# Second norm, router logits order and the on-chip gather of rows for experts 0 and 1

A Trainium2 kernel in raw Bass, reviewed for correctness before it was run.

## The reference

~~~python
import jax, jax.numpy as jnp
from jax import lax
import numpy as np
D_MODEL = 1024
BATCH = 1
SEQ = 256
DEPTH = 1
DEC_BATCH = 8
DEC_SEQ = 8
PAST_LEN = 2048
PAGE_SIZE = 128
W_LRU = D_MODEL
N_LRU_BLOCKS = 8
LRU_BLOCK = W_LRU // N_LRU_BLOCKS
CONV_WIDTH = 4
LRU_C = 8.0
RWKV_HEAD = 64
N_RWKV_HEADS = D_MODEL // RWKV_HEAD
W_RWKV = N_RWKV_HEADS * RWKV_HEAD
LORA_W = 64
LORA_A = 64
LORA_G = 160
RWKV_COLS = 3 * W_RWKV + LORA_W + LORA_A + LORA_G
GN_EPS = 64e-5
IN_COLS = 2 * W_LRU + RWKV_COLS + 2 * D_MODEL
N_GROUPS = 4
EXPERTS_PER_GROUP = 8
N_EXPERTS = N_GROUPS * EXPERTS_PER_GROUP
D_EXPERT = 256
TOP_K_INNER = 2
NORM_EPS = 1e-6
kernel_name = 'hawk_rwkv7_hier_moe_step'
def _rmsnorm(x, gain):
    xf = x.astype(jnp.float32)
    return xf * lax.rsqrt(jnp.mean(xf * xf, axis=-1, keepdims=True) + NORM_EPS) * gain
def _causal_conv(xa, buf, w, b):
    T = xa.shape[1]
    xp = jnp.concatenate([buf.astype(jnp.float32), xa.astype(jnp.float32)], axis=1)
    out = b + sum(w[j] * xp[:, j:j + T] for j in range(CONV_WIDTH))
    return out, xp[:, T:]
def _lin_combine(left, right):
    a_l, b_l = left
    a_r, b_r = right
    return a_l * a_r, a_r * b_l + b_r
def _rglru(x, h0, wx, bx, wa, ba, a_param, reset_first):
    B, T, _ = x.shape
    x = x.astype(jnp.float32)
    xb = x.reshape(B, T, N_LRU_BLOCKS, LRU_BLOCK)
    gate_x = jax.nn.sigmoid(jnp.einsum('btnd,nde->btne', xb, wx).reshape(B, T, W_LRU) + bx)
    gate_a = jax.nn.sigmoid(jnp.einsum('btnd,nde->btne', xb, wa).reshape(B, T, W_LRU) + ba)
    log_a = LRU_C * gate_a * jax.nn.log_sigmoid(a_param)
    a = jnp.exp(log_a)
    mult = jnp.sqrt(-jnp.expm1(2.0 * log_a))
    if reset_first:
        mult = mult.at[:, 0].set(1.0)
    bterm = x * gate_x * mult
    a_cum, b_cum = lax.associative_scan(_lin_combine, (a, bterm), axis=1)
    h = b_cum + a_cum * h0.astype(jnp.float32)[:, None]
    return h, h[:, -1]
def _wkv_scan(r, decay, k, v, aa, bb, S0):
    def step(S, inp):
        r_t, w_t, k_t, v_t, a_t, b_t = inp
        Sa = jnp.einsum('bhij,bhj->bhi', S, a_t)
        S = S * w_t[:, :, None, :] + Sa[..., None] * b_t[:, :, None, :] + v_t[..., None] * k_t[:, :, None, :]
        y = jnp.einsum('bhij,bhj->bhi', S, r_t)
        return S, y
    xs = tuple(jnp.moveaxis(z, 1, 0) for z in (r, decay, k, v, aa, bb))
    S, ys = lax.scan(step, S0, xs)
    return jnp.moveaxis(ys, 0, 1), S
def _rwkv7(P, prev, S0, mu, w0, w2, a0, a2, g2, k_k, k_a, r_k, ln_w, ln_b):
    B, T, _ = P.shape
    P = P.astype(jnp.float32)
    P_prev = jnp.concatenate([prev.astype(jnp.float32)[:, None], P[:, :-1]], axis=1)
    Pm = P + (P_prev - P) * mu
    c1, c2, c3 = W_RWKV, 2 * W_RWKV, 3 * W_RWKV
    r, k, v, xw, xa, xg = jnp.split(Pm, [c1, c2, c3, c3 + LORA_W, c3 + LORA_W + LORA_A], axis=-1)
    w_log = -jax.nn.softplus(-(w0 + jnp.tanh(xw) @ w2)) - 0.5
    decay = jnp.exp(-jnp.exp(w_log))
    a = jax.nn.sigmoid(a0 + xa @ a2)
    g = jax.nn.sigmoid(xg) @ g2
    hs = (B, T, N_RWKV_HEADS, RWKV_HEAD)
    kk = (k * k_k).reshape(hs)
    kk = kk / jnp.maximum(jnp.sqrt(jnp.sum(kk * kk, axis=-1, keepdims=True)), 1e-12)
    k = k * (1.0 + (a - 1.0) * k_a)
    rh, kh, vh, ah = r.reshape(hs), k.reshape(hs), v.reshape(hs), a.reshape(hs)
    y, S = _wkv_scan(rh, decay.reshape(hs), kh, vh, -kk, kk * ah, S0.astype(jnp.float32))
    mean = jnp.mean(y, axis=-1, keepdims=True)
    var = jnp.mean(jnp.square(y - mean), axis=-1, keepdims=True)
    yn = ((y - mean) * lax.rsqrt(var + GN_EPS)).reshape(B, T, W_RWKV) * ln_w + ln_b
    bonus = jnp.sum(rh * kh * r_k, axis=-1, keepdims=True) * vh
    out = (yn + bonus.reshape(B, T, W_RWKV)) * g
    return out, P[:, -1], S
def _hier_moe(x, rg, rgb, re, reb, wg, wu, wd):
    B, T, D = x.shape
    t = x.reshape(B * T, D)
    pg = jax.nn.softmax((t @ rg + rgb).astype(jnp.float32), axis=-1)
    p_top, g_idx = lax.top_k(pg, 1)
    le = (t @ re + reb).astype(jnp.float32).reshape(-1, N_GROUPS, EXPERTS_PER_GROUP)
    le_g = jnp.take_along_axis(le, g_idx[:, :, None], axis=1)[:, 0]
    q, e_idx = lax.top_k(jax.nn.softmax(le_g, axis=-1), TOP_K_INNER)
    q = q / jnp.sum(q, axis=-1, keepdims=True)
    w_grp = jnp.sum(jax.nn.one_hot(e_idx, EXPERTS_PER_GROUP) * q[..., None], axis=1)
    comb = (jax.nn.one_hot(g_idx[:, 0], N_GROUPS)[:, :, None] * w_grp[:, None, :] * p_top[:, :, None]).reshape(-1, N_EXPERTS)
    h = jax.nn.silu(jnp.einsum('nd,edf->nef', t, wg)) * jnp.einsum('nd,edf->nef', t, wu)
    h = h * comb[:, :, None]
    y = jnp.einsum('nef,efd->nd', h, wd)
    return y.reshape(B, T, D)
def _layer(x, conv_buf, h0, shift_prev, wkv0, reset_first, norm1, w_in, conv_w, conv_b, lru_wx, lru_bx, lru_wa, lru_ba, lru_a_param, rwkv_mu, rwkv_w0, rwkv_w2, rwkv_a0, rwkv_a2, rwkv_g2, rwkv_k_k, rwkv_k_a, rwkv_r_k, rwkv_ln_w, rwkv_ln_b, w_out, norm2, router_group, router_group_b, router_expert, router_expert_b, exp_gate, exp_up, exp_down):
    xn = _rmsnorm(x, norm1)
    proj = xn @ w_in
    s1 = W_LRU
    s2 = 2 * W_LRU
    s3 = s2 + RWKV_COLS
    s4 = s3 + D_MODEL
    lru_x, lru_y, rw, gate_lru, gate_rwkv = jnp.split(proj, [s1, s2, s3, s4], axis=-1)
    xc, new_conv = _causal_conv(lru_x, conv_buf, conv_w, conv_b)
    h, h_last = _rglru(xc, h0, lru_wx, lru_bx, lru_wa, lru_ba, lru_a_param, reset_first)
    out_lru = h * jax.nn.gelu(lru_y)
    out_rwkv, new_shift, new_wkv = _rwkv7(rw, shift_prev, wkv0, rwkv_mu, rwkv_w0, rwkv_w2, rwkv_a0, rwkv_a2, rwkv_g2, rwkv_k_k, rwkv_k_a, rwkv_r_k, rwkv_ln_w, rwkv_ln_b)
    merged = jax.nn.sigmoid(gate_lru) * out_lru + jax.nn.sigmoid(gate_rwkv) * out_rwkv
    x = x + merged @ w_out
    x = x + _hier_moe(_rmsnorm(x, norm2), router_group, router_group_b, router_expert, router_expert_b, exp_gate, exp_up, exp_down)
    return x, new_conv, h_last, new_shift, new_wkv
def setup_inputs(seed: int = 0) -> dict:
    key = jax.random.key(seed)
    ks = iter(jax.random.split(key, 64))
    f32 = jnp.float32
    def nrm(shape, scale):
        return scale * jax.random.normal(next(ks), shape, f32)
    def uni(shape, lo, hi):
        return jax.random.uniform(next(ks), shape, f32, lo, hi)
    L = DEPTH
    a_lru = uni((L, W_LRU), 0.9, 0.999) ** (1.0 / LRU_C)
    return {
        'x_prompt': nrm((BATCH, SEQ, D_MODEL), 1.0),
        'x_sample': nrm((DEC_BATCH, DEC_SEQ, D_MODEL), 1.0),
        'state_conv': nrm((L, DEC_BATCH, CONV_WIDTH - 1, W_LRU), 1.0),
        'state_lru': nrm((L, DEC_BATCH, W_LRU), 0.5),
        'state_shift': nrm((L, DEC_BATCH, RWKV_COLS), 1.0),
        'state_wkv': nrm((L, DEC_BATCH, N_RWKV_HEADS, RWKV_HEAD, RWKV_HEAD), 0.3),
        'norm1': 1.0 + nrm((L, D_MODEL), 0.05),
        'w_in': nrm((L, D_MODEL, IN_COLS), D_MODEL ** -0.5),
        'conv_w': nrm((L, CONV_WIDTH, W_LRU), CONV_WIDTH ** -0.5),
        'conv_b': nrm((L, W_LRU), 0.02),
        'lru_wx': nrm((L, N_LRU_BLOCKS, LRU_BLOCK, LRU_BLOCK), LRU_BLOCK ** -0.5),
        'lru_bx': nrm((L, W_LRU), 0.02),
        'lru_wa': nrm((L, N_LRU_BLOCKS, LRU_BLOCK, LRU_BLOCK), LRU_BLOCK ** -0.5),
        'lru_ba': nrm((L, W_LRU), 0.02),
        'lru_a_param': jnp.log(a_lru) - jnp.log1p(-a_lru),
        'rwkv_mu': uni((L, RWKV_COLS), 0.0, 1.0),
        'rwkv_w0': uni((L, W_RWKV), -6.0, 1.0),
        'rwkv_w2': nrm((L, LORA_W, W_RWKV), 0.5 * LORA_W ** -0.5),
        'rwkv_a0': nrm((L, W_RWKV), 0.1),
        'rwkv_a2': nrm((L, LORA_A, W_RWKV), 0.5 * LORA_A ** -0.5),
        'rwkv_g2': nrm((L, LORA_G, W_RWKV), LORA_G ** -0.5),
        'rwkv_k_k': 0.85 + nrm((L, W_RWKV), 0.05),
        'rwkv_k_a': 1.0 + nrm((L, W_RWKV), 0.05),
        'rwkv_r_k': nrm((L, N_RWKV_HEADS, RWKV_HEAD), 0.1),
        'rwkv_ln_w': 1.0 + nrm((L, W_RWKV), 0.05),
        'rwkv_ln_b': nrm((L, W_RWKV), 0.02),
        'w_out': nrm((L, D_MODEL, D_MODEL), D_MODEL ** -0.5),
        'norm2': 1.0 + nrm((L, D_MODEL), 0.05),
        'router_group': nrm((L, D_MODEL, N_GROUPS), D_MODEL ** -0.5),
        'router_group_b': nrm((L, N_GROUPS), 0.01),
        'router_expert': nrm((L, D_MODEL, N_EXPERTS), D_MODEL ** -0.5),
        'router_expert_b': nrm((L, N_EXPERTS), 0.01),
        'exp_gate': nrm((L, N_EXPERTS, D_MODEL, D_EXPERT), D_MODEL ** -0.5),
        'exp_up': nrm((L, N_EXPERTS, D_MODEL, D_EXPERT), D_MODEL ** -0.5),
        'exp_down': nrm((L, N_EXPERTS, D_EXPERT, D_MODEL), D_EXPERT ** -0.5),
        'final_norm': 1.0 + nrm((D_MODEL,), 0.05),
    }
def reference(x_prompt, x_sample, state_conv, state_lru, state_shift, state_wkv, norm1, w_in, conv_w, conv_b, lru_wx, lru_bx, lru_wa, lru_ba, lru_a_param, rwkv_mu, rwkv_w0, rwkv_w2, rwkv_a0, rwkv_a2, rwkv_g2, rwkv_k_k, rwkv_k_a, rwkv_r_k, rwkv_ln_w, rwkv_ln_b, w_out, norm2, router_group, router_group_b, router_expert, router_expert_b, exp_gate, exp_up, exp_down, final_norm):
    f32 = jnp.float32
    hp = x_prompt
    hs = x_sample
    conv_p, lru_p, shift_p, wkv_p = [], [], [], []
    conv_s, lru_s, shift_s, wkv_s = [], [], [], []
    for l in range(DEPTH):
        lp = (norm1[l], w_in[l], conv_w[l], conv_b[l], lru_wx[l], lru_bx[l], lru_wa[l], lru_ba[l], lru_a_param[l], rwkv_mu[l], rwkv_w0[l], rwkv_w2[l], rwkv_a0[l], rwkv_a2[l], rwkv_g2[l], rwkv_k_k[l], rwkv_k_a[l], rwkv_r_k[l], rwkv_ln_w[l], rwkv_ln_b[l], w_out[l], norm2[l], router_group[l], router_group_b[l], router_expert[l], router_expert_b[l], exp_gate[l], exp_up[l], exp_down[l])
        hp, c, h, s, w = _layer(hp, jnp.zeros((BATCH, CONV_WIDTH - 1, W_LRU), f32), jnp.zeros((BATCH, W_LRU), f32), jnp.zeros((BATCH, RWKV_COLS), f32), jnp.zeros((BATCH, N_RWKV_HEADS, RWKV_HEAD, RWKV_HEAD), f32), True, *lp)
        conv_p.append(c)
        lru_p.append(h)
        shift_p.append(s)
        wkv_p.append(w)
        hs, c, h, s, w = _layer(hs, state_conv[l], state_lru[l], state_shift[l], state_wkv[l], False, *lp)
        conv_s.append(c)
        lru_s.append(h)
        shift_s.append(s)
        wkv_s.append(w)
    y_prompt = _rmsnorm(hp, final_norm)
    y_sample = _rmsnorm(hs, final_norm)
    return (y_prompt, y_sample, jnp.stack(conv_p), jnp.stack(lru_p), jnp.stack(shift_p), jnp.stack(wkv_p), jnp.stack(conv_s), jnp.stack(lru_s), jnp.stack(shift_s), jnp.stack(wkv_s))
_drawn_inputs = setup_inputs
def setup_inputs(seed=0):
    import zlib
    import numpy as np
    out = dict(_drawn_inputs(seed))
    spreads = {}
    factors = {'lru_bx': 8.0,
     'lru_ba': 8.0,
     'router_group_b': 4.088,
     'router_expert_b': 3.698,
     'rwkv_ln_b': 5.541}
    for name, (base, spread) in spreads.items():
        noise = np.random.default_rng([zlib.crc32(name.encode()), seed]).standard_normal(out[name].shape)
        drawn = base * np.exp(spread * noise) if base else spread * noise
        out[name] = __import__('jax').numpy.asarray(drawn.astype(out[name].dtype))
    for name, factor in factors.items():
        out[name] = (out[name] * factor).astype(out[name].dtype)
    return out
~~~

## The kernel before

This version passed the check below.

Parts that the change does not touch are left out, as marked.

~~~python
from contextlib import ExitStack
import concourse.bass as bass
from concourse import mybir
F32 = mybir.dt.float32
I32 = mybir.dt.int32
U32 = mybir.dt.uint32
ALU = mybir.AluOpType
ACT = mybir.ActivationFunctionType
AX = mybir.AxisListType
P = 128
D = 1024
KC = D // P
NPROMPT = 256
NB, TB = 8, 8
NSAMPLE = NB * TB
N = NPROMPT + NSAMPLE
TILES = [(0, 128), (128, 128), (256, 64)]
HEAD = 64
PAIRS = 8
CH = 64
NCH = NPROMPT // CH
BLK = 32
RWKV = 3 * D + 64 + 64 + 160
NMU = 27
GN_EPS = 64e-5
EPS = 1e-6
E_M05 = 0.6065306597126334
NG, NE_G, NE, DE = 4, 8, 32, 256
CAP = 64
NOV = (2 * N) // (CAP + 1)
QROWS = 512
RING = 6
EMPTY = 4096
COL = {"lx": 0, "ly": D, "r": 2 * D, "k": 3 * D, "v": 4 * D, "gl": 2 * D + RWKV, "gr": 3 * D + RWKV}
NEXT = ("zw", "r", "za", "k", "v", "ss", "lx")
TURN = [("ly", "a"), ("zw", "a"), ("za", "a"), ("bon", "a"), ("r", "a"), ("k", "a"), ("v", "a"), ("gl", "a"),
# ... lines 37 to 48 left out
AHEAD = Products([(n, dict(TURN)[n]) for n in ("r", "zw", "za", "k", "v", "ss", "lx")], [])
FULL = Products(TURN, AHEAD.order)
ROWS = [(4 * g, 4 * g + 4) for g in range(6)] + [(24, 26), (26, 27)]
OWN = [x for x in TURN if x[0] not in NEXT]
LAST = Products(OWN[:2] + [(f"rows{g}", "a") for g in range(6)] + OWN[2:3] + [("rows6", "a"), ("rows7", "a")] + OWN[3:], AHEAD.order)
VEC = {"conv_w": 0, "conv_b": 32, "lru_bx": 40, "lru_ba": 48, "a_param": 56, "w0": 64, "a0": 72,
       "k_k": 80, "k_a": 88, "r_k": 96, "ln_w": 104, "ln_b": 112, "norm1": 120}
VECTORS = [("norm1", "norm1"), ("w0", "rwkv_w0"), ("a0", "rwkv_a0"), ("lru_bx", "lru_bx"), ("lru_ba", "lru_ba"),
           ("a_param", "lru_a_param"), ("k_k", "rwkv_k_k"), ("conv_w", "conv_w"), ("conv_b", "conv_b"),
           ("k_a", "rwkv_k_a"), ("r_k", "rwkv_r_k"), ("ln_w", "rwkv_ln_w"), ("ln_b", "rwkv_ln_b")]
CONST = {}
# ... lines 60 to 65 left out
NCONST = _at
NFIRST = CONST["blk"][0]
def make_consts():
# ... lines 69 to 90 left out
    put("m0", np.tile(1.0 - start, (P, 1)))
    put("m1", np.tile(start * 1.0, (P, 1)))
# ... lines 93 to 96 left out
    put("e64", np.tile(np.arange(NE) * CAP + 1, (P, 1)))
    put("g4", np.tile(NG - np.arange(NG), (P, 1)))
    put("g8", np.tile(NE_G - np.arange(NE_G), (P, 1)))
    put("j9", np.tile(np.arange(NOV), (P, 1)))
    put("misc", np.tile([[-0.5 * E_M05, GN_EPS, EPS, 1.0]], (P, 1)))
    put("j64", np.tile(np.arange(CAP) + 1, (P, 1)))
    put("k64", np.tile(np.arange(NE + NOV + 1) * CAP + 0.5, (P, 1)))
# ... lines 104 to 118 left out
DVE_AHEAD = 29
DVE_LRU, DVE_TAIL = 4, 5
DVE_PER = 57
def hawk_rwkv7_moe(nc, a, o):
    ctx = ExitStack()
    with ctx:
        def sb(name, shape, dt=F32):
            return ctx.enter_context(nc.sbuf_tensor(name, shape, dt))
        sems = {}
        def S(name):
            if name not in sems:
                sems[name] = ctx.enter_context(nc.semaphore("s_" + name))
            return sems[name]
        bank = [ctx.enter_context(nc.psum_tensor(f"bank{j}", [P, 512], F32)) for j in range(8)]
# ... lines 133 to 140 left out
        NROWS = NMU + 2 * KC
# ... lines 142 to 206 left out
        X, AK = part(5, BLK), part(5, CH)
        W, W5 = part(5, BLK // 2), part(4, BLK)
        TM = part(960)
        UV = part(10, HEAD)
# ... lines 211 to 260 left out
        ONE_HOT, ON_CHIP = 2, 2
# ... lines 262 to 292 left out
        LAST_OF = {buf(e): e for e in range(NE)}
# ... lines 294 to 316 left out
        OH = [wkv[:, 6656 + 96 * q:6752 + 96 * q].rearrange("p (t g e) -> p t g e", t=3, g=NG) for q in range(2)]
# ... lines 318 to 330 left out
        xn2d = nc.dram_tensor("xn2d", (N, D), F32, kind="Internal").ap()
        ybuf = nc.dram_tensor("ybuf", (2 * QROWS, D), F32, kind="Internal").ap()
# ... lines 333 to 579 left out
        def _(pe):
# ... lines 581 to 595 left out
            def states():
# ... lines 597 to 599 left out
                for c in range(NMU):
                    w = min(P, RWKV - c * P)
                    tr(bank[1][0:w, 8 * c:8 * c + 8], shrows[:, c * P:c * P + w], ident[0:8, 0:8])
                tr(bank[2][:, 256:256 + NMU + KC], murows[0:NMU + KC, :], ident[0:NMU + KC, 0:NMU + KC]).then_inc(S("vecT"), 1)
            pe.wait_ge(S("xnT"), 6)
            for j, (n, w) in enumerate((("lx", 128), ("ly", 128), ("gl", 32))):
# ... lines 606 to 615 left out
            def room(L, i, name):
# ... lines 617 to 620 left out
                if j >= 0:
                    e, n = L.taken(i, j)
                    pe.wait_ge(S("taken_" + e), n)
            def proj(L, i, name, p, k0=0, k1=KC, needs=None):
                if k0 == 0:
                    room(L, i, name)
# ... lines 627 to 645 left out
            def turn(i, first, last):
                L = LAST if last else FULL
# ... lines 648 to 665 left out
                for j in range(2):
# ... lines 667 to 672 left out
                    tr(b[:, 384:512], vm[:, 128 - c0:256 - c0], ident)
                    tr(b[:, 256:384], ar[:, 0, c0:c0 + 128], ident).then_inc(S("tm_ps"), 1)
                def samples():
                    pe.wait_ge(S("am"), i * 3 + 3)
# ... lines 677 to 769 left out
                pe.wait_ge(S("w_gr"), i * 16 + 16)
                def gate(k0, k1, needs=None):
                    for k in range(k0, k1):
                        if needs and k == k1 - 1:
# ... lines 774 to 795 left out
                def from_state(c):
# ... lines 797 to 800 left out
                    mm(bank[6][:, 128 * (c // 2):128 * (c // 2) + 128], pt[:, w:w + 2 * CH], St, start=False, stop=True,
                       skip_group_check=True).then_inc(S("u_ps"), 1)
                    mm(bank[5][:, 128 * c:128 * c + 128], ident, St, start=True, stop=False, skip_group_check=True)
                    mm(bank[3][:, cols], St, ar[:, 1, cols], start=(c == 1), stop=False, skip_group_check=True)
                def to_state(c):
# ... lines 806 to 808 left out
                    mm(bank[5][:, 128 * c:128 * c + 128], TM[:, 384 * j + 128 * e:384 * j + 128 * e + 128],
                       UV[:, n:n + 2, :].rearrange("p h v -> p (h v)"), start=(c == 0), stop=True, skip_group_check=True)                        .then_inc(S("st_ps"), 1)
                def inside(c):
                    j, e = c // 2, c % 2
# ... lines 813 to 839 left out
                q.then_inc(S("y_ps"), 1)
                def lx(k0, k1):
                    for k in range(k0, k1):
                        q = mm(tpbank(L, "lx"), wbuf["lx"][:, k, :], xnT[:, k, :], start=(k == 0), stop=(k == KC - 1))
# ... lines 844 to 880 left out
            turn(PAIRS - 1, False, True)
            def out(t, k0, k1):
                t0, n = TILES[t]
                for k in range(k0, k1):
# ... lines 885 to 895 left out
                if k1 == KC or t == 2:
                    q.then_inc(S("wo_ps"), 1)
            def x2(t):
                n = TILES[t][1]
                pe.wait_ge(S("x1r"), t + 1)
                if t == 2:
                    pe.wait_ge(S("xn2T"), 3)
                    for c in range(4):
                        q = tr(bank[7][:, c * P:c * P + P], x1h[:, c * P:c * P + P], ident)
                    q.then_inc(S("x2T_ps"), 1)
                    return
                for j in range(2):
                    if t:
                        pe.wait_ge(S("xn2T"), 2 * t + j - 1)
                    for c in range(4):
                        d = (4 * j + c) * P
                        q = tr(bank[0 if j else 7][:, c * P:c * P + n], x1[0:n, t, d:d + P], ident[0:n, 0:n])
                    q.then_inc(S("x2T_ps"), 1)
            def both_halves(n_sq):
                pe.wait_ge(S("sumsq"), n_sq)
                for h in range(2):
                    q = mm(bank[1][at64(h), 0:1], C("i64"), rowst[:, 2:3], start=True, stop=True)
                q.then_inc(S("sum2"), 1)
            ob = [bank[j] for j in (0, 3, 4, 6, 2)]
            pe.wait_ge(S("sout"), PAIRS)
            out(0, 0, KC)
            for c in range(KC):
                q = tr(bank[1 if c < 4 else 5][0:36, 128 * (c % 4):128 * (c % 4) + 128], lastL[:, c, :], ident)
            q.then_inc(S("rowL_ps"), 1)
            out(1, 0, KC)
            def logits(t):
                t0, n = TILES[t]
                pe.wait_ge(S("xn2T"), min(2 * t + 2, 5))
                for k in range(KC):
                    for r in ([slice(0, P)] if t < 2 else [at64(0), at64(1)]):
                        q = mm(bank[4 if t == 2 else 5][r, 64 * t:64 * t + NG + NE], xn2T[:, k, t0:t0 + n], rw[:, k, :], start=(k == 0), stop=(k == KC - 1))
                return q
            x2(0)
            out(2, 0, 4)
            x2(1)
            pe.wait_ge(S("rowP_c"), 1)
            pe.wait_ge(S("rw_n"), 1)
            logits(0)
            out(2, 4, KC)
            logits(1).then_inc(S("lg_ps"), 1)
            x2(2)
            both_halves(6)
            logits(2).then_inc(S("lg_ps"), 1)
            unread(bank[2][:], 5)
            pe.wait_ge(S("Mk"), 1)
            ones, tri = C("ones"), C("tri")
            mm(bank[6][:, 0:64], tri, Mk[:, 0:2, :], start=True, stop=False, skip_group_check=True)
            for h in range(2):
                mm(bank[6][at64(h), 64:96], tri[0:64, 0:64], Mk[0:64, 2, :], start=False, stop=False, skip_group_check=True)
            mm(bank[6][:, 32:128], ones, Mk[:, 0, None, :].broadcast_to([P, 3, NE]), start=False, stop=False, skip_group_check=True)
            mm(bank[6][:, 64:128], ones, Mk[:, 1, None, :].broadcast_to([P, 2, NE]), start=False, stop=False, skip_group_check=True)
            mm(bank[6][:, 96:128], ones[0:64, :], Mk[0:64, 2, :], start=False, stop=True, skip_group_check=True).then_inc(S("cnt_ps"), 1)
            unread(bank[2][:], 1)
            pe.wait_ge(S("disp"), 1)
            for h in range(2):
                b, c = bank[3 if h else 0], slice(512 * h, 512 * h + 512)
                for t in range(2):
                    mm(b[:], disp[:, t].rearrange("p e s -> p (e s)"), xn2[:, t, c], start=(t == 0), stop=False)
                mm(b[:], disp[at64(h), 2].rearrange("p e s -> p (e s)"), xn2h[at64(h), :], start=False, stop=True).then_inc(S("rows_ps"), 1)
            pe.wait_ge(S("rows_c"), 2)
            for k in range(KC):
                c = P * (k % 4)
                q = tr(bank[1 if k < 4 else 4][:, c:c + P], xg01[:, k:D:KC], ident)
                if k % 4 == 3:
                    q.then_inc(S("gT_ps"), 1)
            def places():
                pe.wait_ge(S("hot"), 1)
                for c in range(6):
                    n = TILES[c % 3][1]
                    for x in range(2):
                        q = mm(bank[1][at64(x), 0:NE + NOV], cell[0:n, c, :], which[0:n, c, :], start=(c == 0), stop=(c == 5),
                               skip_group_check=True)
                q.then_inc(S("idx_ps"), 1)
            def T(b, src, top):
                r = at64(1 if top else 0)
                for k in range(KC):
                    q = tr(b[:, CAP * k:CAP * k + CAP], src[:, k:D:KC], ident[r, r])
                return q
            def GU(b, xT, w, e=None):
                for k in range(KC):
                    if e is not None and k % 4 == 0:
                        pe.wait_ge(S("gT"), e // 2 * 2 + 1 + k // 4)
                    for f in range(2):
                        q = mm(b[64 * f:64 * f + 64, 0:256], xT[:, k, :], gate_up(w, k)[:, :, 128 * f:128 * f + 128],
                               start=(k == 0), stop=(k == KC - 1))
                return q
            def DN(b, w):
                for j in range(2):
                    for d in range(2):
                        q = mm(b[64 * d:64 * d + 64, :], hT[:, 64 * j:64 * j + 64], down(w, j, d), start=(j == 0), stop=(j == 1))
                return q
            def landed(e, what):
                if e == RING:
# ... lines 994 to 1008 left out
            def turn_h(e):
                pe.wait_ge(S("h"), e + 1)
                tr(bank[4][:, 0:128], hh, ident).then_inc(S("hT_ps"), 1)
            def dn(e):
                pe.wait_ge(S("hT"), e + 1)
# ... lines 1014 to 1072 left out
            with pe.If(n_ov > 0):
                with pe.Fori(0, NOV) as j:
# ... lines 1075 to 1083 left out
                    pe.wait_ge(S("h"), j + (NE + 1))
                    tr(bank[3][:, 256:384], hh, ident).then_inc(S("hT_ps"), 1)
                    pe.wait_ge(S("hT"), j + (NE + 1))
                    mm(bank[6][:, 0:128], ident, ident, start=True, stop=True)
# ... lines 1088 to 1094 left out
        def _(act):
            A = nc.scalar.activation
# ... lines 1097 to 1106 left out
            for t, (_, n) in enumerate(TILES):
                act.wait_ge(S(f"x_in{t}"), 16)
                A(xn[0:n, t, :], xt[0:n, t, :], ACT.Square, accum_out=rowst[0:n, t:t + 1]).then_inc(S("sumsq"), 1)
                act.wait_ge(S("sumsq"), t + 1)
                A(rowst[0:n, 3 + t:4 + t], rowst[0:n, t:t + 1], ACT.Sqrt, bias=misc[0:n, 2:3], scale=1.0 / D).then_inc(S("rms"), 1)
            act.wait_ge(S("vecc"), 1)
            A(lst[:, 0, :], vT[:, VEC["a_param"]:VEC["a_param"] + 8], ACT.Abs).then_inc(S("lsa"), 1)
            act.wait_ge(S("lsa"), 1)
            A(lst[:, 1, :], lst[:, 0, :], ACT.Exp, scale=-1.0).then_inc(S("lsa"), 1)
            act.wait_ge(S("lsa"), 2)
            A(lst[:, 2, :], lst[:, 1, :], ACT.Ln, bias=misc[:, 3:4]).then_inc(S("lsa"), 1)
            for j, (n, w) in enumerate((("r", 128), ("k", 128), ("v", 32))):
                act.wait_ge(S("pre_mm"), j + 1)
                act.wait_ge(S("zeroed"), 3)
                A(pad1[n][0:w, 1:257], bank[5 + j][0:w, 0:256], ACT.Copy)
                A(seq(pad1[n], 257, 1, 1, 9)[0:w], s88(bank[5 + j][0:w, 256:N]), ACT.Copy).then_inc(S("pre_c"), 1)
            act.wait_ge(S("pre_mix"), 1)
            A(lw[0:64, 0, :], lw[0:64, 0, :], ACT.Tanh)
            A(lw[:, 1, :], lw[:, 1, :], ACT.Tanh, scale=0.5)
            A(lw[0:32, 2, :], lw[0:32, 2, :], ACT.Tanh, scale=0.5).then_inc(S("lwt"), 1)
            def evac_pad(L, i, name, buf, pad):
                tp_ready(act, L, i, name)
                A(buf[:, pad:pad + 256], tpbank(L, name)[:, 0:256], ACT.Copy)
                A(seq(buf, pad + 256, pad, pad, pad + TB), s88(tpbank(L, name)[:, 256:N]), ACT.Copy).then_inc(S("taken_a"), 1)
            def evac_mix(L, i, p, n):
                act.wait_ge(S("mixed"), p * 3 + (1 + "rkv".index(n)))
                evac_pad(L, i, n, pad1[n], 1)
            def decay(L, i, p):
# ... lines 1135 to 1137 left out
                A(ex[:, 0:256].rearrange("p (u c) -> p u c", c=CH)[:, :, 1:CH], wsh[:, 0:256].rearrange("p (u c) -> p u c", c=CH)[:, :, 0:CH - 1],
                  ACT.Exp, scale=-0.5 * E_M05)
                A(s88(ex[:, 256:N])[:, :, 1:TB], s88(wsh[:, 256:N])[:, :, 0:TB - 1], ACT.Exp, scale=-0.5 * E_M05).then_inc(S("dec"), 1)
            def rate_in(L, i, p):
                tp_ready(act, L, i, "zw")
                if L is AHEAD:
                    act.wait_ge(S("dve_pre"), 9)
                A(tw[:], tpbank(L, "zw"), ACT.Tanh, bias=half[:, bass.ds(p, 1)], scale=0.5).then_inc(S("taken_a"), 1)
            def rate(L, i, p):
                tp_ready(act, L, i, "za")
                A(ta[:], tpbank(L, "za"), ACT.Tanh, bias=half[:, bass.ds(p + 8, 1)], scale=0.5).then_inc(S("taken_a"), 1)
            def key(p):
                act.wait_ge(S("mixed"), p * 3 + 5)
                A(kk2[:], km[:], ACT.Square, scale=vT[:, bass.ds(p + VEC["k_k"], 1)]).then_inc(S("kk2"), 1)
            def rows(L, i, g):
                c0, w = P * ROWS[g][0], min(P * ROWS[g][1], RWKV) - P * ROWS[g][0]
                tp_ready(act, L, i, f"rows{g}")
                dst = rowP[0][:, c0:c0 + w] if g < 5 else rowP[1][:, c0 - NROW0:c0 - NROW0 + w]
                A(dst, bank[L.bank(f"rows{g}")][0:9, 0:w], ACT.Copy).then_inc(S("taken_a"), 1)
            def norm(L, i):
                taken(act, L, i, "ss")
                A(nrm[:], nrm[:], ACT.Sqrt).then_inc(S("nrm"), 1)
            def turn(i, first, last):
                L = LAST if last else FULL
# ... lines 1162 to 1164 left out
                A(ysq[:], tpbank(L, "ly"), ACT.Square)
                A(ysb[:], tpbank(L, "ly"), ACT.Copy).then_inc(S("taken_a"), 1)
                if not last:
                    rate_in(L, i, i + 1)
                    rate(L, i, i + 1)
                for j in range(2):
                    if j:
                        tp_ready(act, L, i, "bon")
                        A(bsum, tpbank(L, "bon"), ACT.Copy).then_inc(S("taken_a"), 1)
                    b = bank[5 + j]
                    act.wait_ge(S("tm_ps"), i * 3 + (j + 1))
# ... lines 1176 to 1185 left out
                act.wait_ge(S("s0t"), i + 1)
                A(s0T[:], bank[4][:].rearrange("p (b v) -> p b v", b=NB), ACT.Copy).then_inc(S("s0c"), 1)
                act.wait_ge(S("akv"), i + 1)
                A(AK[:], bank[5][:, 0:N].rearrange("p (u c) -> p u c", u=5), ACT.Copy).then_inc(S("akv_c"), 1)
                act.wait_ge(S("u_gelu"), i + 1)
                A(tu[:], tu[:], ACT.Tanh, scale=0.7978845608028654).then_inc(S("tu"), 1)
                if last:
                    for g in range(6):
# ... lines 1194 to 1200 left out
                tp_ready(act, L, i, "gl")
                A(tgl[:], tpbank(L, "gl"), ACT.Tanh, scale=0.5).then_inc(S("taken_a"), 1)
                if last:
                    rows(L, i, 6)
# ... lines 1205 to 1209 left out
                tp_ready(act, L, i, "gx")
                A(tgx[:], tpbank(L, "gx"), ACT.Tanh, bias=half[:, bass.ds(i + 16, 1)], scale=0.5).then_inc(S("taken_a"), 1)
                tp_ready(act, L, i, "ga")
                A(tga[:], tpbank(L, "ga"), ACT.Tanh, bias=half[:, bass.ds(i + 24, 1)], scale=0.5).then_inc(S("taken_a"), 1)
                taken(act, L, i, "ga")
                A(la[:], tga[:], ACT.Exp, bias=ls4[:, bass.ds(i, 1)], scale=ls4[:, bass.ds(i, 1)])
                A(lth[:], tga[:], ACT.Tanh, bias=ls4[:, bass.ds(i, 1)], scale=ls4[:, bass.ds(i, 1)]).then_inc(S("la"), 1)
                def u_copy(c):
                    j, e = c // 2, c % 2
                    act.wait_ge(S("u_ps"), i * NCH + c + 1)
                    A(UV[at64(e), 4 * j + 2 * e:4 * j + 2 * e + 2, :],
                      bank[6][at64(e), 128 * j:128 * j + 128].rearrange("p (h v) -> p h v", h=2), ACT.Copy).then_inc(S("uv"), 1)
                if not last:
                    norm(L, i)
                u_copy(0)
                act.wait_ge(S("pu_ps"), i + 1)
                A(pt[:, pt_at[3]:pt_at[3] + 2 * CH], bank[4][:, 192:N], ACT.Copy)
                A(pt[:, 0:3 * CH], bank[4][:, 0:192], ACT.Copy).then_inc(S("pu"), 1)
                u_copy(1)
                act.wait_ge(S("sm_ps"), i + 1)
                A(ysm[:].rearrange("p x b t -> p b x t"), bank[7][:, 0:128].rearrange("p (b x t) -> p b x t", b=NB, x=2),
                  ACT.Copy).then_inc(S("ysm"), 1)
                u_copy(2)
                act.wait_ge(S("us_ps"), i + 1)
# ... lines 1234 to 1237 left out
                tp_ready(act, L, i, "gr")
                A(tgr[:], tpbank(L, "gr"), ACT.Tanh, scale=0.5).then_inc(S("taken_a"), 1)
                act.wait_ge(S("m2"), i + 1)
                A(lm[:], lm[:], ACT.Sqrt).then_inc(S("lm"), 1)
# ... lines 1242 to 1250 left out
                for h in range(2):
                    A(so_p[at64(h), :], bank[4][at64(h), at64(h)], ACT.Copy)
                A(so_s[:], bank[7][:].rearrange("p (b c) -> p b c", b=4), ACT.Copy).then_inc(S("sout"), 1)
                tp_ready(act, L, i, "var")
                A(gns[:], tpbank(L, "var"), ACT.Sqrt, bias=misc[:, 1:2]).then_inc(S("taken_a"), 1)
# ... lines 1256 to 1276 left out
            def square(t, ready):
                n = TILES[t][1]
                act.wait_ge(S(ready), t + 1)
                if t == 2:
                    A(xn2h, x1h, ACT.Square, accum_out=rowst[:, 2:3]).then_inc(S("sumsq"), 1)
                else:
                    A(xn2[0:n, t, :], x1[0:n, t, :], ACT.Square, accum_out=rowst[0:n, t:t + 1]).then_inc(S("sumsq"), 1)
            def root(t, k):
                n = TILES[t][1]
                if t == 2:
                    act.wait_ge(S("sum2"), k)
                    A(rowst[:, 5:6], bank[1][:, 0:1], ACT.Sqrt, bias=misc[:, 2:3], scale=1.0 / D).then_inc(S("rms"), 1)
                    return
                act.wait_ge(S("sumsq"), 3 * k + t + 1)
                A(rowst[0:n, 3 + t:4 + t], rowst[0:n, t:t + 1], ACT.Sqrt, bias=misc[0:n, 2:3], scale=1.0 / D).then_inc(S("rms"), 1)
            def cols(t):
                t0, n = TILES[t]
                if t == 2:
                    act.wait_ge(S("x2T_ps"), 5)
                    A(xn2T[:, :, t0:N].rearrange("p (h c) t -> p c h t", h=2), bank[7][:].rearrange("p (c h t) -> p c h t", c=4, h=2),
                      ACT.Copy).then_inc(S("xn2T"), 1)
                    return
                for j in range(2):
                    act.wait_ge(S("x2T_ps"), 2 * t + j + 1)
                    A(xn2T[:, 4 * j:4 * j + 4, t0:t0 + n],
                      bank[0 if j else 7][:].rearrange("p (c t) -> p c t", c=4)[:, :, 0:n], ACT.Copy).then_inc(S("xn2T"), 1)
            square(0, "x1r")
            root(0, 1)
            act.wait_ge(S("rowL_ps"), 1)
            A(rowL[0], bank[1][0:36, :], ACT.Copy)
            A(rowL[1], bank[5][0:36, :], ACT.Copy).then_inc(S("rowP_c"), 1)
            act.wait_ge(S("rowP_c"), 1)
            for h in range(2):
                c = slice(512 * h, 512 * h + 512)
                for dst, src in ((o["conv_p"][0, 0][:, c], rowL[h][0:3, :]), (o["conv_s"][0].rearrange("b j d -> (b j) d")[:, c], rowL[h][3:27, :]),
                                 (o["lru_p"][0][:, c], rowL[h][27:28, :]), (o["lru_s"][0][:, c], rowL[h][28:36, :])):
                    act.dma_start(dst, src).then_inc(S("rows_out"), 16)
            square(1, "x1r")
            root(1, 1)
            cols(0)
            cols(1)
            square(2, "x1r")
            cols(2)
            root(2, 1)
            for t in range(2):
                act.wait_ge(S("xn2"), t + 1)
                act.dma_start(xn2d[t * P:t * P + P, :], xn2[:, t, :]).then_inc(S("xn2d"), 16)
            act.wait_ge(S("xn2"), 3)
            for h in range(2):
                act.dma_start(xn2d[NPROMPT:N, 512 * h:512 * h + 512], xn2h[at64(h), :]).then_inc(S("xn2d"), 16)
            act.wait_ge(S("dexp"), 1)
            A(dg[:], dg[:], ACT.Exp).then_inc(S("gexp"), 1)
            act.wait_ge(S("dexp"), 2)
            A(r1[:, :, 7:8], r1[:, :, 6:7], ACT.Exp).then_inc(S("gexp"), 1)
            for j in range(2):
                act.wait_ge(S("rows_ps"), j + 1)
                A(xg01[:, 512 * j:512 * j + 512], bank[3 if j else 0][:], ACT.Copy).then_inc(S("rows_c"), 1)
            for e in range(NE):
                act.wait_ge(S("gu"), e + 1)
                if e:
                    act.wait_ge(S("h"), e)
                A(th, bank[2 + e % 2][:, 0:128], ACT.Tanh, scale=0.5).then_inc(S("th"), 1)
                if e:
                    act.wait_ge(S("dn"), e)
                act.wait_ge(S("hT_ps"), e + 1)
                A(hT, bank[4][:, 0:128], ACT.Copy).then_inc(S("hT"), 1)
                if e in (14, 16):
                    part = (e - 14) // 2
                    act.wait_ge(S("late_ps"), 3 + part)
                    A(fnb[:, 512 * part:512 * part + 512], bank[5][:], ACT.Copy).then_inc(S("late"), 1)
                if e == NE - 2:
                    act.wait_ge(S("late"), 4)
                    for h in range(2):
                        A(fnh[at64(h), :], fnb[at64(h), 512 * h:512 * h + 512], ACT.Copy).then_inc(S("late"), 1)
            act.wait_ge(S("ov"), 1)
            n_ov = act.value_load(ovi[0:1, NOV:NOV + 1], min_val=0, max_val=NOV)
            with act.If(n_ov > 0):
                with act.Fori(0, NOV) as j:
                    act.wait_ge(S("gu"), j + (NE + 1))
                    A(th, bank[3][:, 0:128], ACT.Tanh, scale=0.5).then_inc(S("th"), 1)
                    act.wait_ge(S("hT_ps"), j + (NE + 1))
                    A(hT, bank[3][:, 256:384], ACT.Copy).then_inc(S("hT"), 1)
            A(warm[:], misc[:, 3:4], ACT.Sqrt)
            for t in range(3):
# ... lines 1361 to 1365 left out
        def _(dve):
            TT, TS, STT, CP = nc.vector.tensor_tensor, nc.vector.tensor_scalar, nc.vector.scalar_tensor_tensor, nc.vector.tensor_copy
            MS = nc.vector.memset
            MUL, ADD, SUB, MAX, MIN = ALU.mult, ALU.add, ALU.subtract, ALU.max, ALU.min
# ... lines 1370 to 1380 left out
            def by_row(t):
                n = TILES[t][1]
                dve.wait_ge(S("rms"), t + 1)
                ch.step(nc.vector.reciprocal(rowst[0:n, 6 + t:7 + t], rowst[0:n, 3 + t:4 + t]))
                TS(rstd[0:n, t, 0:n], ident[0:n, 0:n], rowst[0:n, 6 + t:7 + t], None, MUL).then_inc(S("xn"), 1)
            def by_column(j):
                t, (t0, n) = j // 2, TILES[j // 2]
# ... lines 1388 to 1431 left out
            for j in range(3):
                q = CP(rowst[:, 9 + j:10 + j], misc[:, 3:4])
                q.then_inc(S("mixed" if j else "pre_mix"), 1)
            CP(rowst[:, 8:9], misc[:, 3:4]).then_inc(S("mixed"), 1)
            dve.wait_ge(S("lwt"), 1)
            ch.go(TS(lw[:, 1, :], lw[:, 1, :], 0.5, 0.5, MUL, ADD))
            TS(lw[0:32, 2, :], lw[0:32, 2, :], 0.5, 0.5, MUL, ADD).then_inc(S("lw"), 1)
            def mixed(ch, L, i, p, n, out):
                taken(dve, L, i, n)
# ... lines 1441 to 1444 left out
            def decays(ch, L, i):
                taken(dve, L, i, "zw")
                ch.step(TS(tw[:], tw[:], 1.0, None, ADD))
                nc.vector.tensor_tensor_scan(wsh[:], C("m0"), tw[:], 0.0, MUL, ADD).then_inc(S("cum"), 1)
            def rates(ch, L, i, p):
                taken(dve, L, i, "za")
# ... lines 1451 to 1458 left out
            def norm2(L, i):
                tp_ready(dve, L, i, "ss")
                TS(nrm[:], tpbank(L, "ss"), 1e-24, None, MAX).then_inc(S("taken_d"), 1)
            def operands(ch, p, part):
                if part == 0:
# ... lines 1464 to 1499 left out
            def turn(i, first, last):
                L = LAST if last else FULL
# ... lines 1502 to 1529 left out
                dve.wait_ge(S("lvY"), i * 6 + 1)
                nc.vector.transpose(X[:], Y[:]).then_inc(S("lvX"), 1)
                taken(dve, L, i, "ly")
                step(TS(ysq[:], ysq[:], 0.044715, 1.0, MUL, ADD))
# ... lines 1534 to 1539 left out
                def level_x(k):
# ... lines 1541 to 1544 left out
                    if k < 4:
                        nc.vector.transpose(Y[:, 0:n, :], X[:, 0:n, :]).then_inc(S("lvY"), 1)
                        return
                    for e in range(2):
# ... lines 1549 to 1606 left out
                step(STT(lm[:], lth[:], -2.0, lm[:], MUL, MUL))
                TS(lm[:], lm[:], 1e-34, None, MAX).then_inc(S("m2"), 1)
                if not last:
                    scaled(ch, i + 1)
# ... lines 1611 to 1649 left out
            mixed(ch, AHEAD, 0, 0, "r", rm)
            decays(ch, AHEAD, 0)
            mixed(ch, AHEAD, 0, 0, "k", km)
            key(ch, 0)
            rates(ch, AHEAD, 0, 0)
            mixed(ch, AHEAD, 0, 0, "v", vm)
            norm2(AHEAD, 0)
            scaled(ch, 0)
            operands(ch, 0, 0)
            operands(ch, 0, 1)
            totals(ch)
            assert ch.n == DVE_AHEAD, ch.n
            turn(0, True, False)
            with dve.Fori(1, PAIRS - 1) as i:
                turn(i, False, False)
            turn(PAIRS - 1, False, True)
            lru_end(LAST, PAIRS - 1, PAIRS - 1)
            tail = Chain(dve, S("dve_tail"), PAIRS - 1, DVE_TAIL)
            for part in range(3):
                gn_end(tail, LAST, PAIRS - 1, PAIRS - 1, part)
            ch = Chain(dve, S("dve_rt"))
            go, step = ch.go, ch.step
            EQ, GE, GT, LE = ALU.is_equal, ALU.is_ge, ALU.is_gt, ALU.is_le
            RED = nc.vector.tensor_reduce
            ob = [bank[j] for j in (0, 3, 4, 6, 2)]
            dve.wait_ge(S("x1_in"), 16 * 3)
            def inverse(t):
                n = P if t == 2 else TILES[t][1]
                step(nc.vector.reciprocal(rowst[0:n, 6 + t:7 + t], rowst[0:n, 3 + t:4 + t]))
            def plain(t):
                dst, x = (xn2h, x1h) if t == 2 else (xn2[:, t, :], x1[:, t, :])
                TS(dst, x, rowst[:, 6 + t:7 + t], None, MUL).then_inc(S("xn2"), 1)
            def scale(t, gains, sem):
                x = x1h if t == 2 else x1[:, t, :]
                STT(x, x, rowst[:, 6 + t:7 + t], gains, MUL, MUL).then_inc(S(sem), 1)
            def logits(t):
                step(STT(lg[:, t, :], bank[4 if t == 2 else 5][:, 64 * t:64 * t + NG + NE], rowst[:, 6 + t:7 + t], rb[:], MUL, ADD))
            dve.wait_ge(S("rt_in"), 16 * 6)
            TT(rw[:], rw[:], muT[:, NMU:, None].broadcast_to([P, KC, NG + NE]), MUL).then_inc(S("rw_n"), 1)
            for t in range(3):
                dve.wait_ge(S("wo_ps"), t + 1 if t < 2 else 4)
                for h in range(2 if t < 2 else 1):
                    c = slice(512 * h, 512 * h + 512)
                    x = x1[:, t, c] if t < 2 else x1h
                    q = TT(x, x, ob[2 * t + h][:], ADD)
                q.then_inc(S("x1r"), 1)
                if t == 2:
                    dve.wait_ge(S("lg_ps"), 1)
                    logits(0)
                    logits(1)
                dve.wait_ge(S("rms"), 4 + t)
                inverse(t)
                plain(t)
            dve.wait_ge(S("lg_ps"), 2)
            logits(2)
            def col(j):
                return r1[:, :, j:j + 1]
            def first_max(x, m, pref, cnd, out, n):
                step(RED(col(m), x, AX.X, MAX))
                step(TT(cnd, x, col(m).broadcast_to([P, 3, n]), EQ))
                step(TT(cnd, cnd, pref[:, None, :].broadcast_to([P, 3, n]), MUL))
                step(RED(col(m + 10), cnd, AX.X, MAX))
                step(TT(out, cnd, col(m + 10).broadcast_to([P, 3, n]), EQ))
            first_max(lg[:, :, 0:NG], 0, C("g4"), cg[:], ohg[:], NG)
            step(TT(le[:], lg[:, :, NG:].rearrange("p t (g e) -> p t e g", g=NG), ohg[:, :, None, :].broadcast_to([P, 3, NE_G, NG]),
                    MUL))
            step(RED(leg[:], le[:], AX.X, ADD))
            first_max(leg[:], 1, C("g8"), cand[:], oh[0][:], NE_G)
            step(STT(leg[:], oh[0][:], -3e38, leg[:], MUL, ADD))
            first_max(leg[:], 2, C("g8"), cand[:], oh[1][:], NE_G)
            step(TT(cand[:], oh[0][:], oh[1][:], ADD))
            TT(Mk[:].rearrange("p t (g e) -> p t g e", g=NG), ohg[:, :, :, None].broadcast_to([P, 3, NG, NE_G]),
               cand[:, :, None, :].broadcast_to([P, 3, NG, NE_G]), MUL).then_inc(S("Mk"), 1)
            TT(dg[:], lg[:, :, 0:NG], col(0).broadcast_to([P, 3, NG]), SUB).then_inc(S("dexp"), 1)
            TT(col(6), col(2), col(1), SUB).then_inc(S("dexp"), 1)
            for q in range(2):
                go(TT(OH[q], ohg[:, :, :, None].broadcast_to([P, 3, NG, NE_G]),
                      oh[q][:, :, None, :].broadcast_to([P, 3, NG, NE_G]), MUL))
            dve.wait_ge(S("Mk"), 1)
            dve.wait_ge(S("cnt_ps"), 1)
            first = sl6[:].rearrange("p (t e) -> p t e", t=3)
            step(STT(first, bank[6][:, 0:96].rearrange("p (t e) -> p t e", t=3)[:, :, 0:ONE_HOT], 1.0, Mk[:, :, 0:ONE_HOT], ADD, MUL))
            TT(disp, first[:, :, :, None].broadcast_to([P, 3, ONE_HOT, CAP]),
               C("j64")[:, None, None, :].broadcast_to([P, 3, ONE_HOT, CAP]), EQ).then_inc(S("disp"), 1)
            go(CP(slot[:], bank[6][:, 0:96].rearrange("p (t e) -> p t e", t=3)))
            go(STT(sl2, bank[6][:, 0:96].rearrange("p (t e) -> p t e", t=3)[:, :, NE - ON_CHIP:], 1.0, Mk[:, :, NE - ON_CHIP:], ADD, MUL))
# ... lines 1736 to 1743 left out
            OH_S = le[:].rearrange("p t e g -> p t (e g)")
# ... lines 1745 to 1874 left out
_INS = ['x_prompt', 'x_sample', 'state_conv', 'state_lru', 'state_shift', 'state_wkv', 'norm1', 'w_in', 'conv_w', 'conv_b',
# ... lines 1876 to 1878 left out
_OUTS = [("y_p", (1, 256, 1024)), ("y_s", (8, 8, 1024)), ("conv_p", (1, 1, 3, 1024)), ("lru_p", (1, 1, 1024)),
         ("shift_p", (1, 1, 3360)), ("wkv_p", (1, 1, 16, 64, 64)), ("conv_s", (1, 8, 3, 1024)), ("lru_s", (1, 8, 1024)),
         ("shift_s", (1, 8, 3360)), ("wkv_s", (1, 8, 16, 64, 64))]
def kernel(**inputs):
# ... lines 1883 to 1891 left out
    for name, x in given.items():
        arrays[f"in_{name}"] = x
        ins[name] = nc.dram_tensor(f"in_{name}", x.shape, _mybir.dt.from_np(x.dtype), kind="ExternalInput").ap()
    for name, shape in _OUTS:
        outs[name] = nc.dram_tensor(f"out_{name}", shape, _mybir.dt.float32, kind="ExternalOutput").ap()
# ... lines 1897 to 1900 left out
~~~

## The change

The change shortens the path from the output projection to the first two experts. The second half of the prompt logits is issued after the sample transposes, so the sample norm chain starts sooner. The normalised sample rows move from the vector engine to the scalar engine, which takes the inverse root through a new semaphore. The one-hot gather now leaves its rows already grouped by `k`, so the transposes read contiguous columns and start as soon as the first half has been copied out.

~~~diff
--- before.py
+++ after.py
@@ -922,12 +922,12 @@
             for c in range(KC):
                 q = tr(bank[1 if c < 4 else 5][0:36, 128 * (c % 4):128 * (c % 4) + 128], lastL[:, c, :], ident)
             q.then_inc(S("rowL_ps"), 1)
             out(1, 0, KC)
-            def logits(t):
+            def logits(t, k0=0, k1=KC):
                 t0, n = TILES[t]
                 pe.wait_ge(S("xn2T"), min(2 * t + 2, 5))
-                for k in range(KC):
+                for k in range(k0, k1):
                     for r in ([slice(0, P)] if t < 2 else [at64(0), at64(1)]):
                         q = mm(bank[4 if t == 2 else 5][r, 64 * t:64 * t + NG + NE], xn2T[:, k, t0:t0 + n], rw[:, k, :], start=(k == 0), stop=(k == KC - 1))
                 return q
             x2(0)
@@ -936,10 +936,11 @@
             pe.wait_ge(S("rowP_c"), 1)
             pe.wait_ge(S("rw_n"), 1)
             logits(0)
             out(2, 4, KC)
-            logits(1).then_inc(S("lg_ps"), 1)
+            logits(1, 0, 4)
             x2(2)
+            logits(1, 4, KC).then_inc(S("lg_ps"), 1)
             both_halves(6)
             logits(2).then_inc(S("lg_ps"), 1)
             unread(bank[2][:], 5)
             pe.wait_ge(S("Mk"), 1)
@@ -951,17 +952,25 @@
             mm(bank[6][:, 64:128], ones, Mk[:, 1, None, :].broadcast_to([P, 2, NE]), start=False, stop=False, skip_group_check=True)
             mm(bank[6][:, 96:128], ones[0:64, :], Mk[0:64, 2, :], start=False, stop=True, skip_group_check=True).then_inc(S("cnt_ps"), 1)
             unread(bank[2][:], 1)
             pe.wait_ge(S("disp"), 1)
+            pe.wait_ge(S("xn2"), 3)
             for h in range(2):
-                b, c = bank[3 if h else 0], slice(512 * h, 512 * h + 512)
-                for t in range(2):
-                    mm(b[:], disp[:, t].rearrange("p e s -> p (e s)"), xn2[:, t, c], start=(t == 0), stop=False)
-                mm(b[:], disp[at64(h), 2].rearrange("p e s -> p (e s)"), xn2h[at64(h), :], start=False, stop=True).then_inc(S("rows_ps"), 1)
-            pe.wait_ge(S("rows_c"), 2)
+                b = bank[3 if h else 0][:].rearrange("s (k q) -> s k q", k=4)
+                for g in range(2):
+                    mm(b, disp[:, g].rearrange("p e s -> p (e s)"), xn2[:, g, :].rearrange("p (q k) -> p k q", k=KC)[:, 4 * h:4 * h + 4, :],
+                       start=(g == 0), stop=False, skip_group_check=True)
+                    if g:
+                        pe.wait_ge(S("rows_g0"), h + 1)
+                    q = mm(b[:, :, at64(g)], disp[at64(g), 2].rearrange("p e s -> p (e s)"),
+                           xn2h[at64(g), :].rearrange("p (q k) -> p k q", k=KC)[:, 4 * h:4 * h + 4, :],
+                           start=False, stop=(g == 1), skip_group_check=True)
+                    q.then_inc(S("rows_ps" if g else "rows_g0"), 1)
             for k in range(KC):
                 c = P * (k % 4)
-                q = tr(bank[1 if k < 4 else 4][:, c:c + P], xg01[:, k:D:KC], ident)
+                if k % 4 == 0:
+                    pe.wait_ge(S("rows_c"), k // 4 + 1)
+                q = tr(bank[1 if k < 4 else 4][:, c:c + P], xg01[:, P * k:P * k + P], ident)
                 if k % 4 == 3:
                     q.then_inc(S("gT_ps"), 1)
             def places():
                 pe.wait_ge(S("hot"), 1)
@@ -1320,8 +1329,10 @@
             root(2, 1)
             for t in range(2):
                 act.wait_ge(S("xn2"), t + 1)
                 act.dma_start(xn2d[t * P:t * P + P, :], xn2[:, t, :]).then_inc(S("xn2d"), 16)
+            act.wait_ge(S("rstd2"), 1)
+            A(xn2h, x1h, ACT.Copy, scale=rowst[:, 8:9]).then_inc(S("xn2"), 1)
             act.wait_ge(S("xn2"), 3)
             for h in range(2):
                 act.dma_start(xn2d[NPROMPT:N, 512 * h:512 * h + 512], xn2h[at64(h), :]).then_inc(S("xn2d"), 16)
             act.wait_ge(S("dexp"), 1)
@@ -1676,10 +1687,9 @@
             def inverse(t):
                 n = P if t == 2 else TILES[t][1]
                 step(nc.vector.reciprocal(rowst[0:n, 6 + t:7 + t], rowst[0:n, 3 + t:4 + t]))
             def plain(t):
-                dst, x = (xn2h, x1h) if t == 2 else (xn2[:, t, :], x1[:, t, :])
-                TS(dst, x, rowst[:, 6 + t:7 + t], None, MUL).then_inc(S("xn2"), 1)
+                TS(xn2[:, t, :], x1[:, t, :], rowst[:, 6 + t:7 + t], None, MUL).then_inc(S("xn2"), 1)
             def scale(t, gains, sem):
                 x = x1h if t == 2 else x1[:, t, :]
                 STT(x, x, rowst[:, 6 + t:7 + t], gains, MUL, MUL).then_inc(S(sem), 1)
             def logits(t):
@@ -1697,10 +1707,14 @@
                     dve.wait_ge(S("lg_ps"), 1)
                     logits(0)
                     logits(1)
                 dve.wait_ge(S("rms"), 4 + t)
-                inverse(t)
-                plain(t)
+                if t < 2:
+                    inverse(t)
+                    plain(t)
+                else:
+                    nc.vector.reciprocal(rowst[:, 8:9], rowst[:, 5:6]).then_inc(S("rstd2"), 1)
+                    dve.wait_ge(S("rstd2"), 1)
             dve.wait_ge(S("lg_ps"), 2)
             logits(2)
             def col(j):
                 return r1[:, :, j:j + 1]
~~~

## The check

The check is the build for the chip, then a run in the instruction-level simulator with its race detector on. The run must end, and the outputs must be finite and agree with the reference within bounds. The ways it can end:

A. it passes
B. a data race: two accesses to the same memory (SBUF, PSUM or DRAM) that nothing orders, a PSUM bank conflict among them
C. a semaphore race: a wait that different increments can meet, or an increment or clear that is not ordered with a wait and can change what the wait sees
D. deadlock or hang: instructions wait on each other for ever, whether the build finds the cycle, the simulator stops, or the run times out
E. NaN or inf turns up in an output or on the way
F. wrong values: finite, but they differ from the reference by more than the check allows
G. a read of memory that was never written or still holds another tile's data, or an access out of bounds
H. the build refuses the kernel: no space, an operand or instruction that the hardware rules do not allow, or a check of the builder such as low-precision accumulation
I. the chip stops the program with an error

## The review, before the run

**Gather layout, the riskiest part.**
- The old transposes read `xg01[:, k:D:KC]`, so chunk k holds d = 8q + k.
- The prompt operand `rearrange("p (q k) -> p k q", k=KC)[:, 4*h:4*h+4, :]` now puts d = 8q + 4h + k' at bank column 128k' + q. ACT copies bank h to `xg01[:, 512*h:...]`, so `xg01[:, P*k:P*k+P]` holds d = 8q + k, as before.
- For samples, `xn2h[at64(g)]` holds d = 512g + c with c = 8q' + k, so q = 64g + q'. The output `b[:, :, at64(g)]` lands on columns 128k' + 64g + q', which is correct.
- Element counts match: 4·128 = 512 and 4·64 = 256.
- `disp[at64(1), 2]` duplicates the sample tokens. The old code already paired it with `xn2h[at64(1)]`.

**PSUM accumulation.**
- The first matmul of each h has `start=True` and covers all 512 columns, so every column's bit is set. The three later ones accumulate, two of them on part of the columns.
- No second start falls in the open group.
- The Trainium skill's PSUM page says that different row tiles must not write one bank at once. The halves use rows 0–63 and 64–127. `pe.wait_ge(S("rows_g0"), h + 1)` separates them; its counts reach 1 and 2 against waits of 1 and 2.
- A half-row matmul next to a full one in one bank already occurs in the count matmuls on bank 6.

**`rows_ps`, `rows_c`.**
- `rows_ps` gets one increment per h, and ACT waits for j+1.
- PE waits for `rows_c` 1 before k=0 and 2 before k=4, which match the 512-column halves those transposes read.
- While ACT reads bank 3, PE writes bank 1, so there is no bank conflict. Bank 4's last reader, the DVE sample logits, precedes `Mk`, which PE has waited on.

**`xn2` now has two producers.**
- DVE makes increments 1 and 2. ACT makes the third only after its own `act.wait_ge(S("xn2"), t + 1)` has reached 2, so no wait can be met by the wrong increment.
- PE adds `pe.wait_ge(S("xn2"), 3)`, which is needed because `disp` no longer implies that `xn2h` is written. ACT's DMA of `xn2h` also waits for 3.

**`xn2h`, `x1h`, `rowst[:, 8:9]`.**
- ACT's Square writes `xn2h` as scratch. It is ordered before the Copy through `sumsq` 6, `both_halves`, and `sum2`.
- DVE writes column 8 from column 5 over all 128 partitions, exactly as `inverse(2)` did. `rstd2` has one increment; ACT and DVE each wait for it before reading.
- Later DVE writes to `x1h` belong to the expert sum and final norm. They follow the gathers and experts, hence ACT's Copy. That code is not shown.

**Deadlock.**
- `lg_ps` 1 now follows `x2(2)`, which needs `x1r` 3 and `xn2T` 3. DVE increments `x1r` for t=2 before waiting on `lg_ps`.
- `xn2T` 3 comes from `cols(1)`, fed by `x2(1)`, which was issued earlier.
- ACT's wait on `rstd2` needs DVE past `rms` 6, which ACT's own earlier `root(2, 1)` supplies once PE has run `both_halves`. PE reaches `both_halves` without needing `rstd2`. No cycle.

**Split logits.** `logits(1)` stays open in bank 5 across transposes into bank 7. `start` and `stop` still sit on k=0 and k=7. DVE reads bank 5 only after `lg_ps` 1.

**Operand rules.**
- A per-partition scale on an activation already appears with `Square`; here it is used with `Copy` and no bias pointer.
- Stride-8 PE reads existed in the old transposes.

**Numerics.** The product with the inverse root is the same, and the one-hot gather only changes summation order.

**Least trust.** ACT now reads `x1h` later than DVE did, and later writers of `x1h` are out of view. Next is the `dve_rt` chain, one step shorter; a fixed count on it in hidden lines would break. No such constant is visible.

A 86%, B 5%, C 1%, D 2%, E 0.5%, F 2.5%, G 1%, H 2%, I 0%

Forecast: A

## The result

The version passed the check. It also gave the right result on a Trainium2 chip.

## An earlier try

An earlier version of this change failed with a data race:

~~~text
PsumBankConflict: PSUM bank conflict (core 0): PE WRITE(bank0) and the earlier PE WRITE(bank0) both use PSUM bank 0, partitions 0-31, and nothing orders them: the earlier instruction is PE instruction #2882 and engine PE is only synchronized with PE instructions through #2878. PSUM collision: two Tensor Engine matmuls from different row tiles (stationary operands at SBUF partitions 0 and 64, tiling mode 64x128) write the same PSUM bank quadrant (partitions 0-127 and 0-127) without ordering. The PE array runs different row tiles of one tiling mode concurrently; on trn2 this is NRT error 1004 (PSUM_COLLISION) at 4 or more fp32 columns per matmul and silently wrong sums at 1-2 columns. Order the two with a semaphore wait, or put them on different banks. (neuron-cc's scheduler fences such pairs, in a pass concourse does not run; Tile serializes the accesses to each PSUM bank.)
Prior Instruction I-2348 :  PE Matmult out=[dt.float32@bank0_set:[[512, 128], [128, 4], [1, 64]]] in=[dt.float32@wkv_set+5120:[[6848, 64], [1, 4], [8, 64]], dt.float32@wkv_set+2816:[[6848, 64], [1, 128]]] start_tensor_calc=False stop_tensor_calc=True tile_size=(64, 128) tile_position=(0, 0) 
[cut]
~~~

From that version to this one:

~~~diff
--- before.py
+++ after.py
@@ -950,26 +950,27 @@
                 mm(bank[6][at64(h), 64:96], tri[0:64, 0:64], Mk[0:64, 2, :], start=False, stop=False, skip_group_check=True)
             mm(bank[6][:, 32:128], ones, Mk[:, 0, None, :].broadcast_to([P, 3, NE]), start=False, stop=False, skip_group_check=True)
             mm(bank[6][:, 64:128], ones, Mk[:, 1, None, :].broadcast_to([P, 2, NE]), start=False, stop=False, skip_group_check=True)
             mm(bank[6][:, 96:128], ones[0:64, :], Mk[0:64, 2, :], start=False, stop=True, skip_group_check=True).then_inc(S("cnt_ps"), 1)
             unread(bank[2][:], 1)
             pe.wait_ge(S("disp"), 1)
             pe.wait_ge(S("xn2"), 3)
             for h in range(2):
                 b = bank[3 if h else 0][:].rearrange("s (k q) -> s k q", k=4)
-                for t in range(2):
-                    mm(b, disp[:, t].rearrange("p e s -> p (e s)"), xn2[:, t, :].rearrange("p (q k) -> p k q", k=KC)[:, 4 * h:4 * h + 4, :],
-                       start=(t == 0), stop=False, skip_group_check=True)
                 for g in range(2):
+                    mm(b, disp[:, g].rearrange("p e s -> p (e s)"), xn2[:, g, :].rearrange("p (q k) -> p k q", k=KC)[:, 4 * h:4 * h + 4, :],
+                       start=(g == 0), stop=False, skip_group_check=True)
+                    if g:
+                        pe.wait_ge(S("rows_g0"), h + 1)
                     q = mm(b[:, :, at64(g)], disp[at64(g), 2].rearrange("p e s -> p (e s)"),
                            xn2h[at64(g), :].rearrange("p (q k) -> p k q", k=KC)[:, 4 * h:4 * h + 4, :],
-                           start=False, stop=True, skip_group_check=True)
-                q.then_inc(S("rows_ps"), 1)
+                           start=False, stop=(g == 1), skip_group_check=True)
+                    q.then_inc(S("rows_ps" if g else "rows_g0"), 1)
             for k in range(KC):
                 c = P * (k % 4)
                 if k % 4 == 0:
                     pe.wait_ge(S("rows_c"), k // 4 + 1)
                 q = tr(bank[1 if k < 4 else 4][:, c:c + P], xg01[:, P * k:P * k + P], ident)
                 if k % 4 == 3:
                     q.then_inc(S("gT_ps"), 1)
             def places():
                 pe.wait_ge(S("hot"), 1)
~~~

## Which parts matter

Each of these was run through the same check:

- the change without its part at lines 940 to 942 (from `logits(1).then_inc(S("lg_ps"), 1)`) of the kernel before: passed the check
- the change without its part at lines 955 to 963 (from `for h in range(2):`) of the kernel before: failed with a data race ("RaceCondition: Single-core race (core 0) / READ(wkv) without proper synchronization with prior op WRITE(wkv) which is Activation instruction #531, but this READ is only synchronized with Activation instructions through #528. / Prior Instruction I-4071 : ACT Activation wait:S[s_rstd2]>=1 out=[dt.float32@wkv_set+5120:[[6848, 128], [1, 512]]] in=[dt.float32@wkv_set+2048:[[6848, 128], [1, 512]], 0, dt.float32@rowst_set+8:[[12, 128], [1, 1]], 0] func=ActivationFunctionType.Copy  update:S[s_xn2]++1")
- the change without its part at lines 1324 to 1324 (from `act.wait_ge(S("xn2"), 3)`) of the kernel before: deadlocked ("DeadlockException: Deadlock detected! / simulate(): machine quiescent with 52 timeline(s) still parked — deadlock: /   core 0 I-2346: parked on DeviceAcquire { device: Engine { engine: PE, component: WAIT_STAGE }, role: OTHER, parts: DeviceParts { mask: 65535, mode: 0 } }")

## Why

The earlier try and the runs with a part left out bear on the first three places below. The rest is read from the code.

**The two half-row matmuls of the gather.** For each h, the sample rows are added by two matmuls, with stationary operands `disp[at64(0), 2]` and `disp[at64(1), 2]`. These are two 64-row tiles writing the same bank and partitions.

Their output columns are disjoint, because `b[:, :, at64(g)]` takes 64 of every 128 columns, but that does not help. The earlier try issued the two back to back with no wait and failed with `PsumBankConflict`. The tool names "different row tiles (stationary operands at SBUF partitions 0 and 64, tiling mode 64x128)".

In the passing version the g=0 half increments `rows_g0`, and `pe.wait_ge(S("rows_g0"), h + 1)` stands before the g=1 half. The increments reach 1 and 2 against waits for 1 and 2. A fixed wait for 1 would have been met already on h=1, leaving that pair with no effective wait between them (not run).

The same edit also put the g=1 prompt matmul between the halves. The wait supplies the order the message asks for. Whether the interleaving alone would satisfy the check was not run.

**The third `xn2`.** DVE used to write `xn2h` before it produced `disp`, so waiting for `disp` was enough. Now ACT writes it with `A(xn2h, x1h, ACT.Copy, scale=rowst[:, 8:9]).then_inc(S("xn2"), 1)`, and `disp` does not follow that Copy.

The new `pe.wait_ge(S("xn2"), 3)` closes that gap. With the old gather block kept, the check reported an unsynchronized read of `wkv` against exactly this Copy. The tool text does not name the reader; the old gather's reads of `xn2h` fit.

The counts agree: DVE makes 1 and 2, and ACT makes 3 only after its own waits for 1 and 2. Without the ACT part the run deadlocked. In code order, PE's wait for 3 comes after its wait for `disp`, and ACT's wait for 3 comes after its two DMAs. With only two increments left in the code shown, neither wait for 3 can be met.

**The split of `logits(1)`.** `x2(2)` now stands before the increment of `lg_ps`. It waits for `x1r` 3, which DVE gives at `q.then_inc(S("x1r"), 1)`, ahead of its `dve.wait_ge(S("lg_ps"), 1)`. Had DVE waited first, each engine would have waited for the other (not run).

The accumulation stays open in bank 5 while `x2(2)` writes bank 7. The change without this part also passed, so the reordering is not needed for correctness.

**The layout.** In the gather bank of half h (bank 0 or 3), column 128k' + q holds d = 8q + 4h + k'. The sample half g lands at q = 64g + q', which is the same d. So `xg01[:, P * k:P * k + P]` holds what `xg01[:, k:D:KC]` held, and chunks 0 to 3 lie in the half that `rows_c` 1 covers. Keeping the strided slice after this regrouping would have mixed the features (not run).

**Accumulation bits.** Only the first matmul for each h has `start=True`, and it covers all 512 columns. The partial writes therefore add to set columns. A start on a half would have cleared the bank's bits (not run).

**The inverse root.** DVE writes column 8 and increments `rstd2`. ACT waits for it before the Copy, and DVE waits for it before `logits(2)` reads the same column.

The evidence does not show how later hidden writers of `x1h` are ordered behind ACT's Copy, only that the detector found no race. It also gives no timing.

## On a chip

This version gave the right result on a Trainium2 chip, so the simulator pass is backed by a run. The Trainium skill's PSUM page says that unordered writes from different row tiles of one tiling mode into one bank and quadrant give error 1004 at four or more fp32 columns, or silently wrong sums at one or two. Nothing shown says how many chip runs there were, so rare timings rest on the waits in the code.

## The review in hindsight

The forecast was right, and two steps decided it.

The first took the rule against different row tiles in one bank, found rows 0–63 and 64–127, and matched `rows_g0` "counts reach 1 and 2 against waits of 1 and 2". The earlier try failed at exactly that place without the wait.

The second said the wait for `xn2` 3 "is needed because `disp` no longer implies that `xn2h` is written". The run that kept the old gather block raced on that very Copy.

The deadlock trace through `x1r`, `lg_ps`, `rms` and `rstd2` also held, and the version without the logits part passed too.

It placed least trust in later writers of `x1h` and in a possible fixed count on the `dve_rt` chain, both in lines left out; neither gave trouble in the run. The runs show where visible code has a thin margin: the order between the row tiles and the wait for ACT's write. The review closed both correctly.

## What to carry to other kernels

When a matmul is split over partition halves of its contraction, check every pair of different row tiles that write one PSUM bank and quadrant. Disjoint columns and program order on the tensor engine do not order two of them in one tiling mode; a wait for the first one's completion increment does, so check that no earlier increment can meet it.
When a write moves to another engine, list every later access to its output, and every later write to its input, that was ordered only through the old engine's program order or later signals. Give each a wait on the new writer, unless it is already ordered behind that write, and recount the increments against every wait on that semaphore.
